# A change to a kernel

A Trainium2 kernel in Tile. Each change is traced through the code before it is run; then its result is given, and at the end why.

## The inputs

From the reference program:

~~~python
D_MODEL = 1024
BATCH = 1
SEQ = 256
DEPTH = 2
LRU_WIDTH = D_MODEL // 2
LRU_HEADS = 8
LRU_HEAD_DIM = LRU_WIDTH // LRU_HEADS
CONV_WIDTH = 4
LRU_C = 8.0
RWKV_WIDTH = D_MODEL // 2
RWKV_HEAD_DIM = 64
RWKV_HEADS = RWKV_WIDTH // RWKV_HEAD_DIM
DECAY_LORA = 64
AAA_LORA = 64
GATE_LORA = 128
RWKV_IN = 3 * RWKV_WIDTH + DECAY_LORA + AAA_LORA + GATE_LORA
EVEN_IN = 2 * LRU_WIDTH + RWKV_IN
GN_EPS = 64e-5
DIFF_HEAD_DIM = 64
DIFF_HEADS = D_MODEL // (2 * DIFF_HEAD_DIM)
DIFF_V_DIM = 2 * DIFF_HEAD_DIM
QKV_DIM = 2 * DIFF_HEADS * 2 * DIFF_HEAD_DIM + DIFF_HEADS * DIFF_V_DIM
ROPE_DIM = DIFF_HEAD_DIM // 4
ROPE_THETA = 500000.0
Q_BLOCK = 128
FFN_DIM = 2816
N_EXPERTS = 8
TOP_K = 2
EXPERT_DIM = 3584
RMS_EPS = 1e-6
kernel_name = 'hybrid_rglru_rwkv7_diffattn_moe'
F32 = jnp.float32
~~~

The reference program's inputs, by name, type and shape:

~~~text
x: float32 [1, 256, 1024]
positions: int32 [1, 256]
e_ln_mix: float32 [1, 1024]
e_w_in: float32 [1, 1024, 2816]
e_conv_w: float32 [1, 4, 512]
e_conv_b: float32 [1, 512]
e_gate_a_w: float32 [1, 8, 64, 64]
e_gate_a_b: float32 [1, 512]
e_gate_x_w: float32 [1, 8, 64, 64]
e_gate_x_b: float32 [1, 512]
e_lru_lambda: float32 [1, 512]
e_shift_mu: float32 [1, 1792]
e_w0: float32 [1, 512]
e_w2: float32 [1, 64, 512]
e_a0: float32 [1, 512]
e_a2: float32 [1, 64, 512]
e_g2: float32 [1, 128, 512]
e_k_k: float32 [1, 512]
e_k_a: float32 [1, 512]
e_r_k: float32 [1, 8, 64]
e_gn_w: float32 [1, 512]
e_gn_b: float32 [1, 512]
e_w_out: float32 [1, 1024, 1024]
e_ln_ffn: float32 [1, 1024]
e_ffn_gate: float32 [1, 1024, 2816]
e_ffn_up: float32 [1, 1024, 2816]
e_ffn_down: float32 [1, 2816, 1024]
o_ln_mix: float32 [1, 1024]
o_w_qkv: float32 [1, 1024, 3072]
o_q_norm: float32 [1, 64]
o_k_norm: float32 [1, 64]
o_lambda_q1: float32 [1, 64]
o_lambda_k1: float32 [1, 64]
o_lambda_q2: float32 [1, 64]
o_lambda_k2: float32 [1, 64]
o_subln: float32 [1, 128]
o_w_o: float32 [1, 1024, 1024]
o_ln_ffn: float32 [1, 1024]
o_router: float32 [1, 1024, 8]
o_moe_gate: float32 [1, 8, 1024, 3584]
o_moe_up: float32 [1, 8, 1024, 3584]
o_moe_down: float32 [1, 8, 3584, 1024]
~~~

## The kernel

This version passes the check below. Parts that the changes do not touch are left out, as marked.

~~~python
import itertools
import math
from contextlib import ExitStack
import numpy as np
import concourse.bass as bass
import concourse.bacc as bacc
import concourse.tile as tile
from concourse import mybir
from concourse.bass_utils import run_bass_kernel_spmd
F32 = mybir.dt.float32
F32R = mybir.dt.float32r
I32 = mybir.dt.int32
# ... lines 13 to 16 left out
PSUM = bass.MemoryType.PSUM
D = 1024
T = 256
NE = 8
# ... lines 21 to 26 left out
NEG = -1.0e30
CAP = 96
CAPS = (96, 96, 96, 96, 96, 64, 64, 64)
BATCHES = ((0,), (5, 1), (2, 6), (3, 4), (7,))
UNITS = (256, 256, 256, 128)
# ... lines 32 to 77 left out
def body(tc, I, out, stop=None):
    nc = tc.nc
    V, S, G, PE = nc.vector, nc.scalar, nc.gpsimd, nc.tensor
    with ExitStack() as ctx:
        def pool(st, name, bufs, **k):
            return st.enter_context(tc.tile_pool(name=name, bufs=bufs, reuse_waits="tile", **k))
        consts = pool(ctx, "consts", 1)
        resid = pool(ctx, "resid", 1)
        raws = [(pool(ctx, "raw", 2), "raw")] * 2
        nraw = [0]
        xr = resid.tile([128, 2, D], F32, name="x")
# ... lines 89 to 97 left out
        def P(name, i=None):
            a, w = PC[name]
            return pc[:, a:a + w] if i is None else pc[:, a + i:a + i + 1]
        ident = C("ident")
        def split(hi, lo, src, E=V):
            S.activation(hi, src, AF.Copy)
            E.tensor_tensor(lo, src, hi.bitcast(F32), op=ALU.subtract)
        wps = [pool(ctx, "wp", 3)] * 3
        nw = [0]
        def load(src, n=2048):
            pl, tag = raws[nraw[0] % len(raws)]
            raw = pl.tile([128, 2048], F32, name="raw", tag=tag)
            nraw[0] += 1
            nc.sync.dma_start(raw[:, :n], src)
            return raw
        def hi_lo():
            pl = wps[nw[0] % len(wps)]
            nw[0] += 1
            w = pl.tile([128, 2, 1024], F32R, name="w")
            return w[:, 0], w[:, 1]
        def wsplit(raw, i):
            hi, lo = hi_lo()
            split(hi, lo, raw[:, i * 1024:(i + 1) * 1024])
            return hi, lo
        def wtile(src, parts, n=2048):
            raw = load(src, n)
            return [wsplit(raw, i) for i in range(parts)]
        class Stream:
            def __init__(self, srcs):
# ... lines 127 to 133 stand in the diff
                return self.raws[self.used - 1]
        def mm(o, l, r, start=True, stop=True):
            PE.matmul(o, l, r, start=start, stop=stop, skip_group_check=True)
        def mm3(o, lh, rh, start, stop):
            mm(o, lh[0], rh[0], start, False)
            mm(o, lh[0], rh[1], False, False)
            mm(o, lh[1], rh[0], False, stop)
        def mm6(prods, start, stop):
            for n, (o, l, r) in enumerate(prods):
                mm(o, l[0], r[0], start and all(o is not q[0] for q in prods[:n]), False)
                mm(o, l[1], r[0], False, False)
            for n, (o, l, r) in enumerate(prods):
                mm(o, l[0], r[1], False, stop and all(o is not q[0] for q in prods[n + 1:]))
        def rsqrt_steps(pl, x, n, name):
# ... lines 148 to 151 left out
            for _ in range(3):
# ... lines 153 to 159 left out
        def result_of(g):
            while True:
                try:
                    next(g)
# ... lines 164 to 167 left out
        def x_part(hT, ps, tag, h, gain, ks=None):
            for k in (range(4 * h, 4 * h + 4, 2) if ks is None else ks):
                p = ps.tile([128, 2, T], F32, name=tag)
# ... lines 171 to 174 left out
                for a in range(2):
                    g = P(gain, k + a)
                    hi = hT[0][:, k + a, :]
                    if len(hT) == 1 and a == 1:
                        V.tensor_scalar(hi, p[:, a, :], g, None, op0=ALU.mult)
                        continue
                    S.activation(hi, p[:, a, :], AF.Copy, scale=g)
                    if len(hT) == 2:
                        V.scalar_tensor_tensor(hT[1][:, k + a, :], p[:, a, :], g, hi.bitcast(F32),
# ... lines 184 to 187 left out
        def rstd_steps(pl, ss, name):
            V.tensor_tensor(ss[:, 0, :], ss[:, 0, :], ss[:, 1, :], op=ALU.add)
            yield
            V.tensor_scalar(ss[:, 0, :], ss[:, 0, :], 1.0 / D, RMS_EPS, op0=ALU.mult, op1=ALU.add)
            yield
            return (yield from rsqrt_steps(pl, ss[:, 0, :], 2, name))
        def rstd(*a):
            return result_of(rstd_steps(*a))
        def add_half(acc, h):
            w = slice(h * 512, (h + 1) * 512)
            for t in range(2):
                V.tensor_tensor(xr[:, t, w], acc[t], xr[:, t, w], op=ALU.add)
        def tok_steps(acc, aT, ks, wt, start, stop):
            for n, k in enumerate(ks):
                hi, lo = wt[n // 2]
                w = slice((n % 2) * 512, (n % 2 + 1) * 512)
                for t in range(2):
                    tt = slice(t * 128, (t + 1) * 128)
# ... lines 206 to 210 left out
        def run(g):
            for _ in g:
                pass
        def seq(*gens):
            for g in gens:
                yield from g
        def together(*gens):
            gens = list(gens)
            while gens:
                gens = [g for g in gens if next(g, g) is not g]
        def dump():
            nc.sync.dma_start(out.rearrange("(t p) d -> p t d", p=128), xr)
        hTp = pool(ctx, "hT", 1)
# ... lines 224 to 226 left out
        with ExitStack() as st:
# ... lines 228 to 232 left out
            hT = new_hT()
# ... lines 234 to 245 left out
            raw0 = raws[0][0].tile([128, 2048], F32, name="raw")
# ... lines 247 to 251 left out
            with tc.tile_pool(name="m_n", bufs=1) as tp:
                ss = ssp.tile([128, 2, 2], F32, name="ss")
                junk = tp.tile([128, 2, 512], F32, name="junk")
                xn = tp.tile([128, 2, D], F32, name="xn")
                rs = [None, None]
                def norm0(t):
# ... lines 258 to 264 left out
                    V.tensor_scalar(s, s, 1.0 / D, RMS_EPS, op0=ALU.mult, op1=ALU.add)
                    yield
                    rs[t] = yield from rsqrt_steps(ssp, s, 1, f"rs{t}")
                p = psw.tile([128, 128], F32, name="pw")
                for _ in range(NWARM):
                    mm(p, ident, ident)
                n0, n1 = norm0(0), norm0(1)
                for _ in range(4):
                    next(n0)
                together(n0, n1)
                wt0 = [hi_lo() for _ in range(2)]
                S.activation(xn[:, 0, :], xr[:, 0, :], AF.Copy, scale=rs[0])
                V.tensor_scalar(xn[:, 1, :], xr[:, 1, :], rs[1], None, op0=ALU.mult)
                S.activation(wt0[0][0], raw0[:, :1024], AF.Copy)
                G.tensor_tensor(wt0[0][1], raw0[:, :1024], wt0[0][0].bitcast(F32), op=ALU.subtract)
                S.activation(wt0[1][0], raw0[:, 1024:], AF.Copy)
                G.tensor_tensor(wt0[1][1], raw0[:, 1024:], wt0[1][0].bitcast(F32), op=ALU.subtract)
# ... lines 282 to 290 left out
                for k in K_ORDER:
                    p, g = pk[k // 2][:, k % 2, :], P("ln0", k)
                    S.activation(hT[0][:, k, :], p, AF.Copy, scale=g)
                    V.scalar_tensor_tensor(hT[1][:, k, :], p, g, hT[0][:, k, :].bitcast(F32),
# ... lines 295 to 300 left out
                raw1 = load(I["w_in"][1])
# ... lines 302 to 306 left out
            def proj(i):
# ... lines 308 to 311 left out
                for k in range(8):
                    w = slice(k * 128, (k + 1) * 128)
                    mm3(p, (hi[:, w], lo[:, w]), (hT[0][:, k, :], hT[1][:, k, :]), k == 0, k == 7)
# ... lines 315 to 323 left out
            with tc.tile_pool(name="m_ci", bufs=1) as tp:
                ci32 = tp.tile([128, NCI], I32, name="ci32")
                nc.sync.dma_start(ci32, I["ci"])
                G.tensor_copy(ci, ci32)
# ... lines 328 to 334 left out
            def shifted(dst, p, i):
                S.activation(dst, p, AF.Copy, scale=omu[:, i:i + 1])
# ... lines 337 to 342 left out
            for i in range(4):
                t_ = ab.tile([128, 2, 2, 2, 2, 128], F32, name=f"AB{i}")
                G.memset(t_, 0.0)
                ABs.append(t_)
                t_ = ab.tile([128, 4, 128], F32, name=f"G{i}")
                G.memset(t_, 0.0)
                Gs.append(t_)
            for i in range(2):
                t_ = ab.tile([128, len(LEVELS), 4, 32], F32, name=f"X{i}")
                for c in range(4):
                    G.tensor_copy(t_[:, :, c, :], id32[:, None, :].to_broadcast([128, len(LEVELS), 32]))
                Xs.append(t_)
                t_ = ab.tile([64, 4, 64], F32, name=f"R64{i}")
                G.memset(t_, 0.0)
                R64s.append(t_)
            G.tensor_tensor(s_, s_, y, op=ALU.mult)
            s2 = dcol(4)
            G.tensor_tensor(s2, s_, s_, op=ALU.mult)
            q_ = dcol(4)
            G.memset(q_, 1.0 / 17.0)
            for c in (15.0, 13.0, 11.0, 9.0, 7.0, 5.0, 3.0, 1.0):
                G.tensor_tensor(q_, q_, s2, op=ALU.mult)
                G.tensor_scalar(q_, q_, 1.0 / c, None, op0=ALU.add)
            G.tensor_tensor(q_, q_, s_, op=ALU.mult)
            sp4, nsp4 = dcol(4), dcol(4)
            G.tensor_scalar(sp4, q_, 2.0, None, op0=ALU.mult)
            G.tensor_tensor(sp4, sp4, y2, op=ALU.add)
            G.tensor_scalar(sp4, sp4, 4.0, None, op0=ALU.mult)
            G.tensor_scalar(nsp4, sp4, -1.0, None, op0=ALU.mult)
            wa = one.tile([128, T], F32, name="wa")
            xg = one.tile([128, T], F32, name="xg")
            def low_rank():
                p = [psw.tile([128, T], F32, name="pw") for _ in range(2)]
                for n, k in enumerate(K_ORDER):
                    w = slice(k * 128, (k + 1) * 128)
                    for i in range(2):
                        for part in range(2):
                            mm(p[i], wt0[i][0][:, w], hT[part][:, k, :], n == 0 and part == 0, False)
                    if n % 2:
                        yield
                for i in range(2):
                    for k in range(8):
                        mm(p[i], wt0[i][1][:, k * 128:(k + 1) * 128], hT[0][:, k, :], False, k == 7)
# ... lines 386 to 389 left out
                S.activation(xg, xg, AF.Tanh, scale=0.5)
# ... lines 391 to 395 left out
            st_ = [{} for _ in range(4)]
            def elem(hp):
                d = st_[hp]
                cs = slice(hp * 128, (hp + 1) * 128)
                k0 = wk.tile([128, T], F32, name="k0")
                shifted(k0, (yield from proj(2 + 3 * hp)), 6 + hp)
                r0 = wk.tile([128, T], F32, name="r0")
                shifted(r0, (yield from proj(3 + 3 * hp)), 2 + hp)
                v0 = wk.tile([128, T], F32, name="v0")
                shifted(v0, (yield from proj(4 + 3 * hp)), 10 + hp)
                pd = pse.tile([128, 2, T], F32, name="pe")
                mm(pd[:, 0, :], lora[:, 0, cs], wa)
                mm(pd[:, 1, :], lora[:, 1, cs], wa)
                ta = wk.tile([128, T], F32, name="ta", bufs=1)
                w = wk.tile([128, T], F32, name="tmp")
                S.activation(w, pd[:, 0, :], AF.Tanh, bias=w0h[:, hp:hp + 1], scale=0.5)
                S.activation(ta, pd[:, 1, :], AF.Tanh, bias=a0h[:, hp:hp + 1], scale=0.5)
                S.activation(w, w, AF.Exp, bias=cdec, scale=-0.5 * C_DECAY)
                yield
                Wc = wk.tile([128, 2, 129], F32, name="Wc", bufs=1)
                Wi = wk.tile([128, 2, 128], F32, name="Wi", bufs=1)
                mid = wk.tile([128, 3], F32, name="mid", bufs=4)
# ... lines 418 to 471 left out
            def scores(hp):
# ... lines 473 to 475 left out
                for l, lhs in enumerate((bw, kw)):
                    pas = [ctile() for _ in range(2)]
                    for t in range(2):
                        for h in range(2):
                            hs = slice(h * 64, (h + 1) * 64)
# ... lines 481 to 485 left out
                pt = ctile()
                for n, a in enumerate((v0[:, 0:128], v0[:, 128:256], bw[:, 0, :], kw[:, 0, :])):
                    PE.transpose(pt[:, n, :], a, ident)
                tok = ab.tile([128, 4, 128], F32, name="tok", bufs=4)
                S.activation(tok, pt, AF.Copy)
                d["tok"] = tok
                yield
            def inverse(hp):
# ... lines 494 to 496 left out
                def blk(i, n=32):
                    return slice(i * n, (i + 1) * n)
                def AT(c, rows, cols):
                    return ABs[hp][rows, 0, c // 2, c % 2, 0, cols]
# ... lines 501 to 507 left out
                for n in range(nl):
# ... lines 509 to 515 left out
                    else:
                        Rp = blocks_mm(lambda c, b: Gm[b, c, :], lambda c, b: X[b, c, :])
                        R = wk.tile([128, 4, 32], F32, name=f"R{q}", bufs=1)
                        S.activation(R, Rp, AF.Copy)
                    Gm = wk.tile([128, 4, 32], F32, name=f"Gm{q}", bufs=1)
                    V.transpose(Gm, Rp)
                    yield
                for i in range(4):
                    G.tensor_copy(Gt[blk(i), :, blk(i)], Gm[blk(i)])
                for i in range(2):
                    S.activation(R64[blk(i), :, blk(i)], Rp[blk(i)], AF.Copy)
# ... lines 527 to 530 left out
                X = wk.tile([128, 4, 32], F32, name=f"R{q}", bufs=1)
                S.activation(X[blk(1)], p[blk(1), :, 0:32], AF.Copy)
# ... lines 533 to 540 left out
                S.activation(Gt[blk(2), :, blk(3)], p[blk(2), :, 0:32], AF.Copy)
                S.activation(Gt[blk(0), :, blk(1)], p[blk(0), :, 0:32], AF.Copy)
# ... lines 543 to 547 left out
                X = wk.tile([128, 4, 64], F32, name=f"X64{q}", bufs=1)
                S.activation(X[hi], p[hi, :, 0:64], AF.Copy)
# ... lines 550 to 555 left out
            def chain(hp):
# ... lines 557 to 560 left out
                for t in range(2):
# ... lines 562 to 565 left out
                    for h in range(2):
                        hv = slice(h * 64, (h + 1) * 64)
                        mm(px[:, 0, hv], AB[:, 1, h, t, 0, :], vt[:, hv], t == 0, True)
                    xs = wk.tile([128, 128], F32, name="xs", bufs=4)
                    S.activation(xs, px[:, 0, :], AF.Copy)
                    yield
                    px = ctile()
                    for h in range(2):
                        hv = slice(h * 64, (h + 1) * 64)
                        mm(px[:, 1, hv], Gf[:, 2 * h + t, :], xs[:, hv])
                    sa = wk.tile([128, 128], F32, name="sa", bufs=4)
                    S.activation(sa, px[:, 1, :], AF.Copy)
                    yield
                    px = ctile()
                    if t == 0:
# ... lines 581 to 583 left out
                        G.memset(Sb, 0.0)
                        for h in range(2):
                            hv = slice(h * 64, (h + 1) * 64)
# ... lines 587 to 591 left out
                    for h in range(2):
                        hv = slice(h * 64, (h + 1) * 64)
                        mm(px[:, 3, hv], AB[:, 1, h, t, 1, :], vt[:, hv], t == 0, False)
                        mm(px[:, 3, hv], AB[:, 0, h, t, 1, :], sa[:, hv], False, True)
                    S.activation(osb[:, t, 2 * hp:2 * hp + 2, :], px[:, 3, :].rearrange("p (h v) -> p h v", h=2),
                                 AF.Copy)
                    yield
            def gnorm(hp):
# ... lines 600 to 604 left out
                o2 = wk.tile([128, 2, 4, 64], F32, name="o2", bufs=1)
# ... lines 606 to 612 left out
                pg = pse.tile([128, 2, T], F32, name="pe")
                for q in range(2):
                    for t in range(2):
                        PE.transpose(pg[:, q, t * 128:(t + 1) * 128],
# ... lines 617 to 620 left out
                for q in range(2):
                    hq = hp + q
                    y_ = wk.tile([128, T], F32, name="tmp")
                    S.activation(y_, pg[:, q, :], AF.Identity, scale=P("gn_w", hq), bias=P("gn_b", hq))
                    V.tensor_tensor(y_, y_, st_[hq]["bon"], op=ALU.add)
                    V.tensor_tensor(y_, y_, pu[:, q, :], op=ALU.mult)
                    split(yT[0][:, 4 + hq, :], yT[1][:, 4 + hq, :], y_)
            hv_ = one.tile([128, 4, T], F32, name="hv")
            def lru(j):
                xc = wk.tile([128, T], F32, name="xc", bufs=1)
                tav = wk.tile([128, T], F32, name="tav", bufs=1)
                txv = wk.tile([128, T], F32, name="txv", bufs=1)
                av = wk.tile([128, T], F32, name="av", bufs=1)
                p = yield from proj(14 + j)
                S.activation(xc, p, AF.Identity, scale=P("cw", 12 + j), bias=P("cb", j))
# ... lines 636 to 642 left out
                S.activation(tav, pgt[:, 0, :], AF.Tanh, scale=0.5, bias=bah[:, j:j + 1])
                S.activation(txv, pgt[:, 1, :], AF.Tanh, scale=0.5, bias=bxh[:, j:j + 1])
                S.activation(av, tav, AF.Exp, scale=nsp4[:, j:j + 1], bias=nsp4[:, j:j + 1])
                S.activation(tav, tav, AF.Tanh, scale=sp4[:, j:j + 1], bias=sp4[:, j:j + 1])
# ... lines 647 to 655 left out
            def lru_gate(*js):
              for j in js:
                p = yield from proj(18 + j)
# ... lines 659 to 662 left out
                S.activation(g2, g2, AF.Tanh, scale=math.sqrt(2.0 / math.pi))
                V.scalar_tensor_tensor(g2, g2, 1.0, p, op0=ALU.add, op1=ALU.mult)
                V.scalar_tensor_tensor(g2, g2, 0.5, hv_[:, j, :], op0=ALU.mult, op1=ALU.mult)
                split(yT[0][:, j, :], yT[1][:, j, :], g2)
# ... lines 667 to 669 left out
            def out_half(kh):
                for h in range(2):
                    pl_, tag = (psc, "pc") if h else (psw, "pw")
                    acc = [pl_.tile([128, 512], F32, name=tag) for _ in range(2)]
                    yield from tok_steps(acc, yT, range(4 * kh, 4 * kh + 4), wtile(I["w_out"][2 * h + kh], 2), True, True)
# ... lines 675 to 677 left out
                    if kh == 1:
                        if h == 1:
                            x_part(hT1, pse, "pe", 1, "ln1")
                        sq_part(ss1, h, wk.tile([128, 512], F32, name="o2", bufs=1))
            ch = [chain(hp) for hp in range(4)]
            def heads():
                yield from low_rank()
                wt1.append(wsplit(raw1, 1))
                for hp in range(4):
                    yield from elem(hp)
                    yield from scores(hp)
                    if hp == 0:
                        nc.sync.dma_start(gw, I["gates"])
            def tail(g, name):
                yield from g
# ... lines 693 to 705 left out
            def step(n):
# ... lines 707 to 711 left out
                if next(g, todo) is todo:
                    del todo[n]
                    return True
                used.append(n)
                cnt = used.count(n)
                if n == "h" and cnt in (24, 42, 60, 78):
                    over.add(f"h{cnt // 18 - 1}")
                elif n in "abcd" and cnt == 14:
                    over.add(f"i{'abcd'.index(n)}")
                elif n == "f" and cnt == 6:
                    over.add("l0")
                elif n == "g" and cnt == 16:
                    over.add("g3")
                elif n in "0123" and cnt == 7:
# ... lines 726 to 728 left out
            for n in PLAN:
                late_.append(n)
                k = 0
                while k < len(late_):
# ... lines 733 to 735 left out
                    elif m not in late_[:k] and step(m):
# ... lines 737 to 745 left out
            raws = raws + [(pool(ctx, "raw2", 5, side="right"), "raw")] * 5
# ... lines 747 to 749 left out
            used.append("N")
# ... lines 751 to 755 left out
            hT = hT1
        if stop == "mix":
            return dump()
        ranks = [0] * NE
        def expert_weights():
            def rows(m, r, u):
                per = 8 if m == "m_gu" else 4
                e = ranks[r]
                for i in range(per * u, per * u + (per if UNITS[u] == 256 else per // 2)):
                    yield I[m][e, i] if isinstance(e, int) else I[m][bass.ds(e, 1), i].rearrange("e p n -> (e p) n")
            last = None
            for r in itertools.chain(*BATCHES):
                for u in range(len(UNITS)):
                    yield from rows("m_gu", r, u)
# ... lines 770 to 776 stand in the diff
        tabp = pool(mid_st, "tabp", 1)
        def tables():
            rows = tabp.tile([128, 5, 64], F32, name="rows")
            nc.scalar.dma_start(rows, I["rows"].broadcast_to([128, 5, 64]))
            posi = tabp.tile([128, 2], I32, name="posi")
            nc.scalar.dma_start(posi, I["pos"])
            posf = tabp.tile([128, 2], F32, name="posf")
            V.tensor_copy(posf, posi)
            ang = tabp.tile([128, 2, 8], F32, name="ang")
            for t in range(2):
                V.tensor_scalar(ang[:, t, :], C("freq"), posf[:, t:t + 1], None, op0=ALU.mult)
            rk = tabp.tile([128, 2, 8], F32, name="rk")
            MAGIC = 12582912.0
            V.tensor_scalar(rk, ang, 1.0 / (2 * math.pi), MAGIC, op0=ALU.mult, op1=ALU.add)
# ... lines 791 to 800 left out
            S.activation(cn, ang, AF.Sin, scale=0.5)
# ... lines 802 to 804 left out
            for q in range(2):
                g1 = rows[:, 4, 16 * q:16 * q + 8][:, None, :].to_broadcast([128, 2, 8])
                g2 = rows[:, 4, 16 * q + 8:16 * q + 16][:, None, :].to_broadcast([128, 2, 8])
# ... lines 808 to 810 left out
            for n in range(2):
                jk = tabp.tile([128, 64], F32, name="jk")
                V.scalar_tensor_tensor(jk, rows[:, 2 * n, :], 1.0, rows[:, 2 * n + 1, :], op0=ALU.mult,
# ... lines 814 to 823 left out
            S.activation(cr[:, 0, :], C("su"), AF.Copy)
            S.activation(cr[:, 1, :], C("ones"), AF.Copy)
# ... lines 826 to 828 left out
        comb2 = rout.tile([128, 2, NE], F32, name="comb2")
# ... lines 830 to 836 left out
        cint = rout.tile([128, 1], I32, name="cint")
# ... lines 838 to 844 left out
        with ExitStack() as st:
# ... lines 846 to 848 left out
            ps = pool(st, "f_ps", 3, space=PSUM)
            pst = pool(st, "f_pst", 1, space=PSUM)
            rs = rstd(ssp, ss1, "rs")
            pr = pst.tile([128, 2, T], F32, name="pt")
# ... lines 853 to 855 left out
            S.activation(rb, pr[:, 0, :], AF.Copy)
            rb2 = rb[:, None, :].to_broadcast([128, 2, T])
            fT = (one.tile([128, 22, T], F32R, name="fThi"), one.tile([128, 22, T], F32R, name="fTlo"))
            def up(src):
                wt = wtile(src, 2)
                p = ps.tile([128, 2, T], F32, name="pu")
                for a in range(2):
                    hi, lo = wt[a]
                    for k in range(8):
                        w = slice(k * 128, (k + 1) * 128)
                        mm3(p[:, a, :], (hi[:, w], lo[:, w]), (hT[0][:, k, :], hT[1][:, k, :]), k == 0, k == 7)
                return p
            def down(acc, h, c):
                if c < 5:
                    wt = wtile(I["f_down"][h, c], 2)
                else:
                    wt = wtile(I["f_dtail"][h], 1, 1024)
                tok_mm(acc, fT, range(4 * c, min(4 * c + 4, 22)), wt, c == 0, c == 5)
            acc = [psa.tile([128, 512], F32, name=f"acc{t}") for t in range(2)]
            for j in range(11):
                pg = up(I["f_gate"][j])
# ... lines 877 to 879 left out
                V.tensor_tensor(g, pg, rb2, op=ALU.mult)
# ... lines 881 to 883 left out
                split(fT[0][:, 2 * j:2 * j + 2, :], fT[1][:, 2 * j:2 * j + 2, :], g)
                if j == 2:
                    tab, nlam, subg, rt = tables()
                if j >= 2 and j % 2 == 0:
                    down(acc, 0, j // 2 - 1)
            hT = new_hT()
            ss2 = ssp.tile([128, 2, 2], F32, name="ss")
            for h in range(2):
                if h == 1:
                    acc = [psa.tile([128, 512], F32, name=f"acc{t}") for t in range(2)]
                for c in range(0 if h else 5, 6):
                    down(acc, h, c)
                add_half(acc, h)
                x_part(hT, pst, "pt", h, "ln2")
# ... lines 898 to 900 left out
        with ExitStack() as st:
# ... lines 902 to 907 left out
            ps = pool(st, "a_ps", 1, space=PSUM)
# ... lines 909 to 913 left out
            def qkv(j):
                pq = [psq.tile([128, 512], F32, name="pq") for _ in range(2)]
                for h in range(2):
                    yield from tok_steps(pq, hT, range(4 * h, 4 * h + 4), wtile(I["w_qkv"][2 * j + h], 2), h == 0, h == 1)
                return pq
            oT = (one.tile([128, 8, T], F32R, name="oThi"), one.tile([128, 8, T], F32R, name="oTlo"))
            qT = [one.tile([128, 8, T], F32, name="qT0")]
            qT.append(two.tile([128, 8, T], F32, name="qT1"))
            def late(n):
                return lp.tile([128, 512], F32, name=n)
            vs = two.tile([128, 2, D], F32, name="vs")
            caus = C("caus")
            def qk_in(hh, d):
# ... lines 927 to 929 left out
                for q in range(2):
                    pq = yield from qkv(2 * q + hh)
                    for t in range(2):
                        sq = late("qsq").rearrange("p (g d) -> p g d", d=64)
                        S.activation(qs[:, q, t], pq[t].rearrange("p (g d) -> p g d", d=64), AF.Copy)
# ... lines 935 to 937 left out
            def qk_fin(hh, d):
# ... lines 939 to 946 left out
                for t in range(2):
# ... lines 948 to 950 left out
                    m = wk.tile([128, 4, 2, 8, 8], F32, name="rm", bufs=1)
# ... lines 952 to 957 left out
                    for q in range(2):
                        p = pss.tile([128, 4, 128], F32, name="pt")
# ... lines 960 to 962 left out
                        S.activation(qT[q][:, 4 * hh:4 * hh + 4, t * 128:(t + 1) * 128], p, AF.Copy,
                                     scale=P("qg" if q == 0 else "kg"))
                        yield
            def v_in(hh):
                pq = yield from qkv(4 + hh)
                for t in range(2):
                    S.activation(vs[:, t, hh * 512:(hh + 1) * 512], pq[t], AF.Copy, scale=rs[:, t:t + 1])
                    yield
            cols = (slice(0, 128), slice(128, 384))
            aTs = [None] * 8
            def soft(h):
# ... lines 974 to 976 left out
                ps_ = [pss.tile([128, 384], F32, name="pt") for _ in range(2)]
                for t in range(2):
                    for c in range(2):
                        cs = slice(c * 64, (c + 1) * 64)
                        mm(ps_[c][:, cols[t]], qT[0][cs, h, t * 128:(t + 1) * 128], qT[1][cs, h, :128 * (t + 1)])
                for c in range(2):
                    for t in range(2):
                        V.tensor_tensor_reduce(out=s[:, c, cols[t]], in0=ps_[c][:, cols[t]],
                                               in1=caus[:, 128 - 128 * t:],
                                               scale=1.0, scalar=2 * NEG, op0=ALU.add, op1=ALU.max,
# ... lines 987 to 989 left out
                for t in range(2):
                    for c in range(2):
                        n = 2 * t + c
                        S.activation(s[:, c, cols[t]], s[:, c, cols[t]], AF.Exp, scale=0.125,
# ... lines 994 to 1002 left out
                pt = ps.tile([128, 4, 128], F32, name="pa")
                for b in range(3):
                    PE.transpose(pt[:, b, :], s[:, 0, b * 128:(b + 1) * 128], ident)
                aTs[h] = aT = wk.tile([128, 3, 128], F32, name="aT", bufs=6)
                S.activation(aT, pt[:, 0:3, :], AF.Copy)
                yield
            def weigh(h0):
                po = pso.tile([128, 2, 2, 128], F32, name="po")
                for a in range(2):
                    aT, vh = aTs[h0 + a], slice((h0 + a) * 128, (h0 + a + 1) * 128)
# ... lines 1013 to 1017 left out
                S.activation(ob, po, AF.Copy)
# ... lines 1019 to 1027 left out
                p = ps.tile([128, 2, 2, 128], F32, name="pa")
# ... lines 1029 to 1031 left out
                hi = oT[0][:, h0:h0 + 2, :]
                lo = oT[1][:, h0:h0 + 2, :]
                pf = p.rearrange("p a t d -> p a (t d)")
                S.activation(hi, pf, AF.Copy, scale=subg)
# ... lines 1036 to 1038 left out
            def w_o(h, wt, kh, t, b0=0):
                tt = slice(t * 128, (t + 1) * 128)
                for b, (hi, lo) in enumerate(wt, b0):
                    k = 4 * kh + 2 * b
                    mm6([(acc[h][t], (oT[0][:, k + i, tt], oT[1][:, k + i, tt]),
                          (hi[:, i * 512:(i + 1) * 512], lo[:, i * 512:(i + 1) * 512])) for i in range(2)],
                        k == 0, k == 6)
            def added(h, t):
                w = slice(h * 512, (h + 1) * 512)
                V.tensor_tensor(xr[:, t, w], acc[h][t], xr[:, t, w], op=ALU.add)
            def turned(h, t):
                p = pss.tile([128, 4, 128], F32, name="pt")
                for k in range(4):
                    PE.transpose(p[:, k, :], xr[:, t, h * 512 + k * 128:h * 512 + (k + 1) * 128], ident)
                S.activation(rT[:, 4 * h:4 * h + 4, t * 128:(t + 1) * 128], p, AF.Copy)
# ... lines 1054 to 1078 left out
            def squared(h, t):
                w = slice(h * 512, (h + 1) * 512)
                S.activation(late("qsq"), xr[:, t, w], AF.Square, accum_out=ss3[:, h, t:t + 1])
            def warm(n):
                p = ps.tile([128, 512], F32, name="pa")
                for _ in range(n):
                    mm(p, cr[:, 0, :], oT[0][:, 0:2, :])
            def stagger(gens):
                live = []
                for g in list(gens) + [None, None]:
                    if g is not None:
                        live.append(g)
                    live = [x for x in live if next(x, x) is not x]
                for g in live:
                    for _ in g:
                        pass
            d0, d1 = {}, {}
            def first_out():
                for h in range(2):
                    acc[h] = [psq.tile([128, 512], F32, name="pq") for _ in range(2)]
# ... lines 1099 to 1114 left out
            def step2(c):
                if any(count2[x] < length[x] for x in todo2[c][1]):
                    return False
                next(todo2[c][0])
                count2[c] += 1
                used2.append(c)
                return True
            late_ = []
            for c in PLAN2:
                late_.append(c)
                k = 0
                while k < len(late_):
# ... lines 1127 to 1129 left out
                    elif m not in late_[:k] and step2(m):
# ... lines 1131 to 1138 left out
            for g, _ in todo2.values():
                assert next(g, g) is g
# ... lines 1141 to 1147 left out
            a_ = nraw[0] % len(raws)
            raws = raws[a_:] + raws[:a_]
            raws = raws[:3] + [(raw5, "raw")] * 2 + [(hTp, "hThi"), (hTp, "hTlo")] + raws[3:]
            nraw[0] = 0
            W = Stream(expert_weights())
            W.load_to(11)
# ... lines 1154 to 1171 left out
            first = top2(0)
            for _ in range(5):
                next(first)
# ... lines 1175 to 1180 left out
            run(first)
# ... lines 1182 to 1185 left out
            second = top2(1)
            for _ in range(5):
                next(second)
                next(norm)
            rs3 = result_of(norm)
            run(second)
# ... lines 1192 to 1196 left out
        with ExitStack() as st:
            wk = pool(st, "e_wk", 2)
            raws = raws + [(wps[0], "w")] * 3 + [(wps[3], "w")] + [(pool(st, "raw3", NR3), "raw")] * NR3
            psg = pool(st, "e_psg", 1, space=PSUM)
            psd = pool(st, "e_psd", 1, space=PSUM)
            ps = pool(st, "e_ps", 3, space=PSUM)
            xa = wk.tile([128, 2, D], F32, name="xa", bufs=1)
# ... lines 1204 to 1213 left out
            def read_ranks():
                for r in range(1, NE):
                    ranks[r] = nc.values_load(rank[0:1, r:r + 1].bitcast(I32), engines=[mybir.EngineType.SP],
                                              min_val=0, max_val=NE - 1)
# ... lines 1218 to 1221 left out
            def onehot(batch, caps, base):
                n = sum(caps)
                oh = wk.tile([128, 2, 2 * CAP], F32, name="oh", bufs=2)
                ohs = wk.tile([128, 2, 2 * CAP], F32, name="ohs", bufs=1)
                for t in range(2):
                    o = 0
                    for r, cap in zip(batch, caps):
                        sl = (slot2 if ranked else slot)[:, t, r:r + 1]
                        iot = C("iota")[:, :cap]
                        if base is not None:
                            V.tensor_scalar(oh[:, t, o:o + cap], iot, float(base + CAPS[r]), sl, op0=ALU.add,
# ... lines 1233 to 1238 left out
            def gather(xg, ohs, k, n):
                p = ps.tile([128, 2, 2 * CAP], F32, name="pt")
# ... lines 1241 to 1243 left out
                S.activation(xg[:, k, :n], p[:, 0, :n], AF.Copy, scale=ln3[:, k:k + 1])
                V.tensor_scalar(xg[:, k + 1, :n], p[:, 1, :n], ln3[:, k + 1:k + 2], None, op0=ALU.mult)
            def back(oT, oh, caps):
                p = ps.tile([128, 2, 2, 128], F32, name="pt")
                o = 0
                for a, cap in enumerate(caps):
                    for t in range(2):
                        PE.transpose(p[:cap, a, t, :], oh[:, t, o:o + cap], ident)
                    S.activation(oT[:cap, a], p[:cap, a], AF.Copy)
                    if cap == 64:
                        V.tensor_copy(oT[64:128, a], p[:64, a])
                    o += cap
            def hidden(W, G, n, xs):
                p = psg.tile([128, 3, 512], F32, name="gu")
                per = 256 // n
                for k in range(8):
                    if k % per == 0:
                        w = W.next()
                    for g in range(G):
                        for c in range(4):
                            o = (k % per * 4 + c) * 2 * n
                            mm(p[32 * c:32 * c + 32, g, :2 * n], xs(k, g), w[:, o:o + 2 * n], k == 0, k == 7)
                sg = wk.tile([128, 3, 256], F32, name="sg", bufs=1)
                S.activation(sg[:, :G, :n], p[:, :G, :n], AF.Silu)
                V.tensor_tensor(sg[:, :G, :n], p[:, :G, n:2 * n], sg[:, :G, :n], op=ALU.mult)
                return sg
            def turn(sg, G, n):
                hT = wk.tile([128, 3, 256], F32, name="hT")
                for g in range(G):
                    V.transpose(hT[:, g, :n], sg[:, g, :n])
                return hT
# ... lines 1275 to 1289 stand in the diff
                            products(i, w, i * 512, DOWN[G][h])
                elif last:
                    w = [W.next(), W.next()]
                    for i in range(n // 32):
                        for h in range(2):
                            products(i, w[h], i * 512, DOWN[G][h])
                else:
                    for i in range(n // 32):
                        if i % 2 == 0:
                            w = W.next()
                        products(i, w, i % 2 * 1024, DOWN[G][0] + DOWN[G][1])
            def give_back(r, a, dn, G, oT, fresh, done):
                n = 32 * G
                yh = wk.tile([128, D], F32R, name="yh", bufs=1)
# ... lines 1304 to 1316 stand in the diff
                def give(h, t):
                    w = slice(h * 512, (h + 1) * 512)
                    p = ps.tile([128, 512], F32, name="pt")
                    if G == 2:
                        mm(p, oT[:, a, t, :], yh[:, w])
                    else:
                        for v in (yh, yl):
                            mm(p, oT[:n, a, t, :], v[:n, w], v is yh, v is yl)
                    V.scalar_tensor_tensor(xa[:, t, w], p, comb2[:, t, r:r + 1], (xr if fresh else xa)[:, t, w],
                                           op0=ALU.mult, op1=ALU.add)
# ... lines 1327 to 1333 stand in the diff
                    caps = caps_of(BATCHES[b])
                    oh, ohs = onehot(BATCHES[b], caps, base)
                    xg = wk.tile([128, 8, 2 * CAP], F32, name="xg")
                    oT = wk.tile([128, 2, 2, 128], F32R, name="ohT", bufs=3)
                    return xg, oT, [lambda k=k: gather(xg, ohs, k, sum(caps)) for k in range(0, 8, 2)] + \
                        [lambda: back(oT, oh, caps)]
                xg, oT, todo = new_batch(0)
                for f in todo[:4]:
                    f()
                later, todo = todo[4:], []
                if first:
                    first()
# ... lines 1346 to 1351 stand in the diff
                        if a == len(batch) - 1 and b < len(BATCHES) - 1:
                            nxg, noT, more = new_batch(b + 1)
                            more, later = more[:2] + later + more[2:], []
                        def xs(k, g):
                            return xg[:, k, at + 32 * g:at + 32 * g + 32]
                        for u, n in enumerate(UNITS):
                            sg = hidden(W, G, n, xs)
                            if last:
                                lr, la, lG, lu, lhT, ldn, loT = last
                                down(W, ldn, lhT, lG, UNITS[lu], lu == 0, lu == len(UNITS) - 1)
# ... lines 1362 to 1368 stand in the diff
                                second = None
                            if u in (0, 3):
                                for f in more[:3 if u == 0 else None]:
                                    f()
                                more = more[3:]
                            else:
                                for f in todo[:2]:
                                    f()
                                todo = todo[2:]
# ... lines 1378 to 1386 stand in the diff
                S.activation(ge[:, :, 1], ge[:, :, 1], AF.Tanh, scale=0.5)
                V.tensor_scalar(ge[:, :, 0], ge[:, :, 1], -0.5, 0.5, op0=ALU.mult, op1=ALU.add)
                V.tensor_scalar(ge[:, :, 1], ge[:, :, 1], 0.5, 0.5, op0=ALU.mult, op1=ALU.add)
                V.tensor_tensor(o12, o12, ge[:, :, :, None].to_broadcast([128, 2, 2, NE]), op=ALU.mult)
                V.tensor_tensor(comb, o12[:, :, 0], o12[:, :, 1], op=ALU.add)
                ordered(comb2, comb, 2)
                for i, (r0, r1) in enumerate(((0, 5), (5, NE))):
                    V.tensor_reduce(cmax[:, i:i + 1], slot2[:, 2, r0:r1], axis=AX.X, op=ALU.max)
                V.tensor_scalar(cmax[:, 1:2], cmax[:, 1:2], float(CAPS[0] - CAPS[7]), None, op0=ALU.add)
                V.tensor_tensor(cmax[:, 0:1], cmax[:, 0:1], cmax[:, 1:2], op=ALU.max)
                V.tensor_copy(cint, cmax[:, 0:1])
            ranked = False
            def first():
                nonlocal ranked
                ranking()
# ... lines 1402 to 1410 stand in the diff
def _pack(inputs):
    f = {k: np.asarray(v) for k, v in inputs.items()}
    cf, ci = _shape_constants()
    A = {"cf": cf, "ci": ci}
    def cols(v):
        return v.reshape(-1, 128).T
    def blocks(w, nk, width):
        R, Cc = w.shape[-2:]
        lead = w.shape[:-2]
        n = len(lead)
        w = w.reshape(lead + (R // (128 * nk), nk, 128, Cc // width, width))
        w = w.transpose(tuple(range(n)) + (n + 3, n, n + 2, n + 1, n + 4))
        return np.ascontiguousarray(w).reshape(lead + (Cc // width * (R // (128 * nk)), 128, nk * width))
    def pairs(w):
        Cc = w.shape[1]
        w = w.reshape(8, 128, Cc // 256, 2, 128).transpose(2, 1, 3, 0, 4)
        return np.ascontiguousarray(w).reshape(Cc // 256, 128, 2048)
    A["x"] = np.ascontiguousarray(f["x"][0].reshape(2, 128, D).transpose(1, 0, 2))
    A["pos"] = np.ascontiguousarray(f["positions"][0].reshape(2, 128).T)
    w = f["e_w_in"][0]
    tiles = [w[:, 2560:2688], w[:, 2688:2816]]
    for hp in range(4):
        for o in (1536, 1024, 2048):
            tiles.append(w[:, o + hp * 128:o + (hp + 1) * 128])
    tiles.append(w[:, :1024])
# ... lines 1436 to 1444 left out
    gu = []
    for a, n in ((0, 256), (1024, 256), (2048, 256), (3072, 128)):
        w = np.stack([f[k][0][..., a:a + 4 * n].reshape(NE, 8, 128, 4, n) for k in ("o_moe_gate", "o_moe_up")], axis=4)
        gu.append(w.reshape(NE, 8, 128, 8 * n) if n == 256 else
                  w.reshape(NE, 4, 2, 128, 1024).transpose(0, 1, 3, 2, 4).reshape(NE, 4, 128, 2048))
    A["m_gu"] = np.ascontiguousarray(np.concatenate(gu, axis=1))
    w = f["o_moe_down"][0]
    parts = []
    for a, n in ((0, 256), (1024, 256), (2048, 256), (3072, 128)):
        v = w[:, a:a + 4 * n].reshape(NE, 4, n // 32, 32, D).transpose(0, 2, 1, 3, 4)
        if n == 256:
            v = v.reshape(NE, 4, 2, 128, D).transpose(0, 1, 3, 2, 4)
        else:
            v = v.reshape(NE, 4, 128, 2, 512).transpose(0, 3, 2, 1, 4)
        parts.append(v.reshape(NE, n // 64, 128, 2 * D))
    A["m_down"] = np.ascontiguousarray(np.concatenate(parts, axis=1))
# ... lines 1461 to 1491 left out
    rows = np.zeros((1, 5, 64), np.float32)
    for n, k in enumerate(("o_lambda_q1", "o_lambda_k1", "o_lambda_q2", "o_lambda_k2")):
        rows[0, n] = f[k][0]
    rows[0, 4, 0:16] = f["o_q_norm"][0][:16]
    rows[0, 4, 16:32] = f["o_k_norm"][0][:16]
    A["rows"] = rows
    return A
def kernel(**inputs):
    A = _pack(inputs)
    nc = bacc.Bacc("TRN2", target_bir_lowering=False, num_devices=1)
    I = {k: nc.dram_tensor(k, v.shape, mybir.dt.from_np(v.dtype), kind="ExternalInput").ap() for k, v in A.items()}
    o = nc.dram_tensor("out_0_dram", (T, D), F32, kind="ExternalOutput").ap()
# ... lines 1504 to 1506 left out
    return r.results[0]["out_0_dram"].reshape(1, T, D)
~~~

## The check

Each version is built for the chip and then run in the instruction-level simulator with its race detector on. The run must end, and the outputs must be finite and agree with the reference within bounds. A version can fail by a data race, a semaphore race, a deadlock, NaN or inf, wrong values, a read of memory that it has not written, or a refusal by the build. The simulator fills memory that was never written with NaN and refuses most reads of bytes that still belong to an earlier tile. Tile gives a tile its slot at its first write; tiles of one tag take their slots in the order in which the code first writes them, while other ready work may be reordered; a deadlock over slots is found when the kernel is built.

## Change 1, to the kernel above

~~~diff
--- before.py
+++ after.py
@@ -127,7 +127,8 @@
                 self.srcs, self.raws, self.used = iter(srcs), [], 0
             def load_to(self, n):
                 while len(self.raws) < n:
-                    self.raws.append(load(next(self.srcs)))
+                    w = next(self.srcs)
+                    self.raws.append(load(w, w.shape[-1]))
             def next(self):
                 self.used += 1
                 self.load_to(self.used)
@@ -770,7 +771,8 @@
                     if last:
                         yield from rows("m_down", *last)
                     last = r, u
-            yield from rows("m_down", *last)
+            for w in rows("m_down", *last):
+                yield from (w[:, :1024], w[:, 1024:])
         rout = pool(ctx, "rout", 1)
         raw5 = pool(ctx, "raw5", 2)
         mid_st = ctx.enter_context(ExitStack())
@@ -1275,15 +1277,22 @@
             DOWN = {3: ([(g, g, 0, 512, 0, 0, 1) for g in range(3)],
                         [(3, 0, 768, 256, 0, 0, 1), (3, 1, 768, 256, 0, 256, 0)] +
                         [(g, g, 512, 256, 1, 0, 1) for g in range(3)] + [(3, 2, 768, 256, 1, 0, 1)]),
-                    2: tuple([(2 * c + g, g, 512 * h + 256 * c, 256, 0, 256 * h, 1 - h)
+                    2: tuple([(2 * c + g, g, 512 * h + 256 * c, 256, h, 0, 1)
                               for c in range(2) for g in range(2)] for h in range(2))}
-            def down(W, dn, hT, G, n, first, last):
+            def down(W, dn, hT, G, n, first, last, fin=None):
                 def products(i, w, o, ps_):
                     for cg, g, a, wd, b, at, fresh in ps_:
                         a = o + (a if not last else a % 512)
-                        mm(dn[32 * cg:32 * cg + 32, b, at:at + wd], hT[:, g, 32 * i:32 * i + 32], w[:, a:a + wd],
+                        mm(dn[b][32 * cg:32 * cg + 32, at:at + wd], hT[:, g, 32 * i:32 * i + 32], w[:, a:a + wd],
                            first and i == 0 and bool(fresh), last and i == n // 32 - 1)
-                if last and G == 2:
+                if fin:
+                    w = [W.next() for _ in range(4)]
+                    for h in range(2):
+                        for i in range(n // 32):
+                            products(i, w[2 * h + i // 2], i % 2 * 512, DOWN[G][h])
+                        if G == 2:
+                            fin(h)
+                elif last and G == 2:
                     for h in range(2):
                         w = W.next()
                         for i in range(n // 32):
@@ -1304,13 +1313,13 @@
                 yl = yh[64:] if G == 2 else wk.tile([128, D], F32R, name="yl", bufs=1)
                 for h in range(2):
                     if G == 2:
-                        parts = [(0, 64, 512 * h + 256 * c, 256, dn[64 * c:64 * c + 64, 0, 256 * h:256 * h + 256])
+                        parts = [(0, 64, 512 * h + 256 * c, 256, dn[h][64 * c:64 * c + 64, :256])
                                  for c in range(2)]
                     elif h == 0:
-                        parts = [(0, 96, 0, 512, dn[:96, 0, :])]
+                        parts = [(0, 96, 0, 512, dn[0][:96, :])]
                     else:
-                        parts = [(0, 96, 512, 256, dn[:96, 1, :256])] + \
-                            [(32 * g, 32, 768, 256, dn[96:128, g // 2, g % 2 * 256:(g % 2 + 1) * 256]) for g in range(3)]
+                        parts = [(0, 96, 512, 256, dn[1][:96, :256])] + \
+                            [(32 * g, 32, 768, 256, dn[g // 2][96:128, g % 2 * 256:(g % 2 + 1) * 256]) for g in range(3)]
                     for p0, np_, c0, wd, src in parts:
                         cs = slice(c0, c0 + wd)
                         split(yh[p0:p0 + np_, cs], yl[p0:p0 + np_, cs], src)
@@ -1327,7 +1336,29 @@
                     if done:
                         nc.sync.dma_start(out[t * 128:(t + 1) * 128, w], xa[:, t, w])
                 return [lambda h=h, t=t: give(h, t) for h in range(2) for t in range(2)]
-            def experts(base, W, first=None, second=None):
+            def give_last(r, a, dn, oT):
+                y = [wk.tile([128, D], F32R, name=n, bufs=1) for n in ("yh", "yl")]
+                y = [v.rearrange("p (h w) -> p h w", h=2) for v in y]
+                def halves(h):
+                    split(y[0][:, h, :256], y[1][:, h, :256], dn[h][:, :256])
+                def give(h, t):
+                    w = slice(h * 512, (h + 1) * 512)
+                    p = ps.tile([128, 512], F32, name="pt")
+                    for v in y:
+                        for c in range(2):
+                            cs = slice(64 * c, 64 * c + 64)
+                            mm(p[:, 256 * c:256 * c + 256], oT[cs, a, t, :], v[cs, h, :256], v is y[0] and c == 0,
+                               v is y[1])
+                    g, x = comb2[:, t, r:r + 1], xa[:, t, w]
+                    if (h, t) == (0, 1):
+                        m = wk.tile([128, 3, 256], F32, name="sg", bufs=1).rearrange("p a b -> p (a b)")[:, :512]
+                        S.activation(m, p, AF.Copy, scale=g)
+                        G.tensor_tensor(x, m, x, op=ALU.add)
+                    else:
+                        V.scalar_tensor_tensor(x, p, g, x, op0=ALU.mult, op1=ALU.add)
+                    (nc.scalar if t else nc.sync).dma_start(out[t * 128:(t + 1) * 128, w], x)
+                return halves, give
+            def experts(base, W, first=None, second=None, at_last=None):
                 def caps_of(batch):
                     return [CAPS[r] if base is None else CAP for r in batch]
                 def new_batch(b):
@@ -1346,6 +1377,8 @@
                 last = None
                 for b, batch in enumerate(BATCHES):
                     for a, r in enumerate(batch):
+                        if at_last and b == len(BATCHES) - 1:
+                            at_last()
                         caps = caps_of(batch)
                         G, at = caps[a] // 32, sum(caps[:a])
                         more = []
@@ -1362,7 +1395,7 @@
                                 if lu == len(UNITS) - 1:
                                     todo += give_back(lr, la, ldn, lG, loT, lr == 0 and base is None, False)
                             if u == 0:
-                                dn = psd.tile([128, 2, 512], F32, name="dn")
+                                dn = [psd.tile([128, 512], F32, name=f"dn{h}") for h in range(2)]
                             last = r, a, G, u, turn(sg, G, n), dn, oT
                             if second and u == 1:
                                 second()
@@ -1378,9 +1411,15 @@
                     if b < len(BATCHES) - 1:
                         xg, oT = nxg, noT
                 lr, la, lG, lu, lhT, ldn, loT = last
-                down(W, ldn, lhT, lG, UNITS[lu], lu == 0, True)
-                for f in give_back(lr, la, ldn, lG, loT, False, True):
-                    f()
+                halves, give = give_last(lr, la, ldn, loT)
+                down(W, ldn, lhT, lG, UNITS[lu], lu == 0, True, halves)
+                if lG == 2:
+                    for h in range(2):
+                        for t in range(2):
+                            give(h, t)
+                else:
+                    for f in give_back(lr, la, ldn, lG, loT, False, True):
+                        f()
             def token_weights():
                 V.tensor_tensor(ge[:, :, 1], m8[:, :, 1], m8[:, :, 0], op=ALU.subtract)
                 V.tensor_tensor(ge[:, :, 1], ge[:, :, 1], rs3, op=ALU.mult)
@@ -1402,9 +1441,12 @@
                 ranked = True
                 W.load_to(len(raws))
                 token_weights()
-            experts(None, W, first, read_ranks)
+            cnt = None
+            def read_count():
+                nonlocal cnt
+                cnt = nc.values_load(cint[0:1, 0:1], min_val=0, max_val=T + CAP)
+            experts(None, W, first, read_ranks, read_count)
             ms.close()
-            cnt = nc.values_load(cint[0:1, 0:1], min_val=0, max_val=T + CAP)
             with tc.If(cnt > CAP):
                 for over in (0, CAP):
                     experts(over, Stream(expert_weights()))
~~~

### Trace

1. Hunks in order.
- `load_to`: loads `w.shape[-1]` columns into the `raw` tile.
- `expert_weights`: the last `m_down` rows are yielded as 1024-column halves.
- `DOWN[2]`: half `h` goes to `dn[h]`, offset 0, always fresh; `down` indexes `dn[b]` and gains a `fin` branch.
- `give_back`: sources re-indexed to `dn[h]`.
- `give_last`: new; tags `yh`, `yl`, `pt`, `sg`; matmuls on `oT[cs]`, `v[cs]` into one `p`; a `G.tensor_tensor`; stores from two queues.
- `at_last` hook in the batch loop.
- `dn` becomes two tiles `dn0`, `dn1` in `psd`.
- Tail of `experts`: `give_last`, `down(..., halves)`, four `give`.
- `cnt` is loaded inside `experts` through `read_count`.

2. Stream. The last unit is u = 3, `UNITS[3]` = 128, `per` = 4, so i runs 12, 13: two rows, now four half-loads. The `fin` branch takes `W.next()` four times; the count agrees. From `_pack`, for n = 128 row 12+h holds output half h, with its 2048 columns as four blocks i of 512. `w[2*h + i//2]` at offset `i % 2 * 512`: h=0, i=0 gives w[0] at 0; i=3 gives w[1] at 512, that is column 1536 of row 12; h=1, i=2 gives w[3] at 0, column 1024 of row 13. With `a % 512` in {0, 256} and `wd` = 256 the highest read ends at 512+256+256 = 1024. For lG = 3, `DOWN[3][0]` has a = 0, wd = 512 and ends at 1024; `DOWN[3][1]` has 768 % 512 = 256 and ends at 1024. All reads stay inside the loaded `raw[:, :1024]`. Four `raw` tiles are live at once; `raws` rotates over more than eleven entries (`W.load_to(11)`), though the tag sizes are partly left out.

3. PSUM space. One tile of 2 × 512 fp32 was two banks; `dn0` and `dn1` are one bank each. `psg` 3 + `psd` 2 + `ps` 3 = 8 banks as before.

4. New `DOWN[2]`. For h: four groups cg = 2c+g = 0..3, each on its own quadrant of `dn[h]`, columns 0:256. Does one start clear another group's bits? The Trainium skill, "PSUM — Partial Sum Buffer", states that a first matmul clears the bits of its bank on the quadrants it writes only. The eight groups (h, cg) sit on eight different bank × quadrant pairs, so `fresh` = 1 for each is right. `dn[h][64c:64c+64, :256]` holds tokens 32g.. and output columns 512h+256c, which is what `give_back` now reads. The G = 3 sources are a pure re-indexing.

5. Which path closes the main pass? `BATCHES[-1]` = (7,), `CAPS[7]` = 64, so lG = 2, la = 0. `fin(h)` is called with the local test `G == 2` in `down`, after the four i trips of half h. `halves(h)` reads `dn[h][:, :256]` on all 128 partitions, all written by the four quadrant groups. It writes `y[.][:, h, :256]`, and `give` reads `v[cs, h, :256]`: the same bytes. `oT[64:128, 0]` is written in `back` by `V.tensor_copy(oT[64:128, a], p[:64, a])` under `cap == 64`, a copy of rows 0:64. So c = 1 multiplies the same one-hot with the second 256 columns; the arithmetic is right.

6. The name `G` in `give_last`. Its parameters are `r, a, dn, oT`, and it is defined beside `experts`, not inside it. The `G, at = ...` assignment is local to `experts`, so `G.tensor_tensor` refers to `nc.gpsimd` from `body`. Its operands `x`, `m` are SBUF; `m` is written by `S.activation(m, p, ...)` first, 512 of 768 columns. The earlier `sg` tile was last read by `turn`, so the single slot frees. Legal.

7. `yh`/`yl` with bufs=1. The previous expert is r = 4, G = 3; its `give_back` comes at u = 0 of expert 7, and its four `give` closures run from `todo[:2]` at u = 1 and u = 2. They precede `halves(0)`, so no slot cycle arises. In the overflow pass (lG = 3) the `y` tiles of `give_last` are never written and take no slot; how the builder treats an untouched tile is not shown.

8. The four matmuls of `give(h, t)`, all into one tile `p` of [128, 512] fp32, one bank:
- M1: y[0], c=0: operands on partitions 0:64, columns 0:256, start True.
- M2: y[0], c=1: operands on partitions 64:128, columns 256:512, start False.
- M3: y[1], c=0: partitions 0:64, columns 0:256.
- M4: y[1], c=1: partitions 64:128, columns 256:512.
Bits: M1 has 128 output partitions and clears the whole bank on four quadrants; M2 finds clear bits and overwrites; M3 and M4 accumulate. The values would be right in sequence.

9. Are M1 and M2 in sequence? The Trainium skill, "TensorE: Matmul & The Clock Gate", states that the row tile follows the start partition of the operands and that matmuls on different row groups run concurrently, a few nanoseconds apart. M1 is row tile 0 with K = 64, M2 is row tile 64. The Trainium skill, "PSUM — Partial Sum Buffer", states that different row tiles must not access one bank at the same time, that software must synchronise them, and that two such writes of one tiling mode into one bank × quadrant raise the collision error, disjoint columns not being a separation. M1 and M2 share the bank and all four quadrants. Tile gives two TensorE instructions queue order only, which does not suffice across row tiles. No line stands between M1 and M2, so nothing else adds a wait. `skip_group_check=True` concerns the accumulation group and orders nothing. By contrast `soft` gives its two row tiles separate tiles `ps_[c]`, and the old `give` used one K = 128 matmul. The pairs M2/M3 and M3/M4 repeat the conflict, in each of four `give` calls.

10. `read_count`. The last batch has one expert, so `at_last` fires once. `cint` is written by `V.tensor_copy(cint, ...)` in `token_weights`, called from `first()` before the batch loop. The load follows its writer, and `cnt` is set before `tc.If`.

11. Stores. `out[t*128:(t+1)*128, w]` for four (h, t) are disjoint; each reads the `x` just written by VectorE or GpSimd, a dependency Tile tracks. A plain fp32 DMA from the scalar queue is legal.

12. Weighing. Stream counts, offsets, banks, written-bits, names and slots close in steps 2 to 7, 10 and 11. The one open fault is step 9: back-to-back matmuls from row tiles 0 and 64 into the single bank of `p` in `give_last`, with nothing but queue order between them. It lies on the main path, at the first `give(0, 0)`, on every schedule. A refusal at build time over the same access is possible but not shown by the printed lines. The forecast is a PSUM bank conflict reported as a data race.

Verdict before the run: it fails with a data race (chance of passing: 17 in 100).

### Result

The version failed with a data race.

~~~text
PsumBankConflict: PSUM bank conflict (core 0): PE WRITE(pt_11942) and the earlier PE WRITE(pt_11942) both use PSUM bank 7, partitions 0-31, and nothing orders them: the earlier instruction is PE instruction #8192 and engine PE is only synchronized with PE instructions through #8175. PSUM collision: two Tensor Engine matmuls from different row tiles (stationary operands at SBUF partitions 0 and 64, tiling mode 64x128) write the same PSUM bank quadrant (partitions 0-127 and 0-127) without ordering. The PE array runs different row tiles of one tiling mode concurrently; on trn2 this is NRT error 1004 (PSUM_COLLISION) at 4 or more fp32 columns per matmul and silently wrong sums at 1-2 columns.
Prior Instruction I-11943 :  PE Matmult wait:S[Activation_49]>=538 out=[dt.float32@pt_11942_set:[[512, 128], [1, 256]]] in=[dt.float32r@yh_11896_set:[[1024, 64], [1, 256]], dt.float32r@ohT_10440_set:[[512, 64], [1, 128]]] start_tensor_calc=True stop_tensor_calc=False tile_size=(64, 128) tile_position=(0, 0) 
Current Instruction I-11944 :  PE Matmult out=[dt.float32@pt_11942_set+256:[[512, 128], [1, 256]]] in=[dt.float32r@yh_11896_set+65536:[[1024, 64], [1, 256]], dt.float32r@ohT_10440_set+32768:[[512, 64], [1, 128]]] start_tensor_calc=False stop_tensor_calc=False tile_size=(64, 128) tile_position=(64, 0) 
~~~

## Trying a fix

Step 9 found this fault: PE I-11943 and I-11944 are M1 and M2, row tiles (0, 0) and (64, 0), both writing `pt_11942` in PSUM bank 7. A repair must give each row tile its own bank; one `pt` tile per `c` does so and keeps the split without partition moves.

~~~diff
--- before.py
+++ after.py
@@ -1344,17 +1344,19 @@
                 def give(h, t):
                     w = slice(h * 512, (h + 1) * 512)
-                    p = ps.tile([128, 512], F32, name="pt")
+                    p = [ps.tile([128, 256], F32, name="pt") for _ in range(2)]
                     for v in y:
                         for c in range(2):
                             cs = slice(64 * c, 64 * c + 64)
-                            mm(p[:, 256 * c:256 * c + 256], oT[cs, a, t, :], v[cs, h, :256], v is y[0] and c == 0,
-                               v is y[1])
+                            mm(p[c], oT[cs, a, t, :], v[cs, h, :256], v is y[0], v is y[1])
                     g, x = comb2[:, t, r:r + 1], xa[:, t, w]
                     if (h, t) == (0, 1):
                         m = wk.tile([128, 3, 256], F32, name="sg", bufs=1).rearrange("p a b -> p (a b)")[:, :512]
-                        S.activation(m, p, AF.Copy, scale=g)
+                        for c in range(2):
+                            S.activation(m[:, 256 * c:256 * c + 256], p[c], AF.Copy, scale=g)
                         G.tensor_tensor(x, m, x, op=ALU.add)
                     else:
-                        V.scalar_tensor_tensor(x, p, g, x, op0=ALU.mult, op1=ALU.add)
+                        for c in range(2):
+                            xc = xa[:, t, h * 512 + 256 * c:h * 512 + 256 * c + 256]
+                            V.scalar_tensor_tensor(xc, p[c], g, xc, op0=ALU.mult, op1=ALU.add)
                     (nc.scalar if t else nc.sync).dma_start(out[t * 128:(t + 1) * 128, w], x)
                 return halves, give
~~~

Each live `pt` tile has its own bank, so row tiles 0 and 64 no longer share one, and each tile starts its own group. A `give` needs two of the three `pt` slots; a reused slot waits for the VectorE or ScalarE read of its earlier tile, which itself waited for the matmuls. Bank total stays eight and no slot cycle arises. The remaining risk is a later fault in the stores or in the moved `cnt` load, hidden until now. Chance of passing: 85 in 100.

The patched version passed the check.

The passing run confirms that one `pt` tile per `c` removes the conflict; the patched version was not run on a chip. It cures the fault. "A repair must give each row tile its own bank" is too strong: one K = 128 matmul over stacked operands, as in the old `give`, or a wait for completion between matmuls of different row tiles, would also keep them apart (neither was run here). Each `give` now takes two of three `pt` slots and reads its result in two instructions, so the second tile of the next call waits for the read of an earlier tile.

## Why change 1 failed

The rule stands in the message and in the Trainium skill, "PSUM — Partial Sum Buffer": different row tiles of one tiling mode run concurrently and may not write one bank × quadrant unsynchronised, whatever the columns. Before the change, `give` for G == 2 used one K = 128 matmul, hence one row tile.

A chip would be harmed: at 256 columns the message and that page give error 1004 (not run on a chip).

The trace in hindsight. Steps 8 and 9 decided it and hold. Step 2 rested on left-out lines for the number of `raw` slots, and step 7 left the builder's treatment of the unwritten `y` tiles open. The build accepted the kernel, which settles step 7 and the refusal doubt of step 12. The patched version keeps the stream, `DOWN[2]` and `read_count` unchanged, so steps 2, 4, 5 and 10 hold in the simulator on the main path; whether the overflow pass (the lG = 3 reads of step 2) ran there is not shown. The M2/M3 and M3/M4 pairs are not named in the message; they likely conflict too (not run), and the patch separates them as well. The trace named no second fault, and the passing run showed none.

To carry over. When a change makes matmuls whose operands start in different row tiles (partitions 0 and 64 here), as by splitting a K = 128 matmul, check that no two of them from different row tiles of one tiling mode write one PSUM bank × quadrant without a wait or an explicit drain between them. Disjoint columns of one bank and TensorE queue order do not separate them; a bank for each row tile does.
